# A change to a kernel

A Trainium2 kernel in raw Bass. Each change is traced through the code before it is run; then its result is given, and at the end why.

## The inputs

From the reference program:

~~~python
D_MODEL = 1024
BATCH = 1
SEQ = 256
DEPTH = 2
RNN_WIDTH = D_MODEL // 2
RNN_BLOCKS = 8
RNN_BLOCK = RNN_WIDTH // RNN_BLOCKS
CONV_WIDTH = 4
RGLRU_C = 8.0
ATTN_HEADS = 4
ATTN_HEAD_DIM = 64
ATTN_V_DIM = 2 * ATTN_HEAD_DIM
QK_WIDTH = ATTN_HEADS * 2 * ATTN_HEAD_DIM
ATTN_WIDTH = ATTN_HEADS * ATTN_V_DIM
ROPE_THETA = 10000.0
Q_BLOCK = 128
NEG_INF = -1e30
SSM_WIDTH = D_MODEL // 2
SSM_GROUP = 16
SSM_GROUPS = SSM_WIDTH // SSM_GROUP
SSM_STATE = 64
N_BRANCH = 3
IN_SPLITS = (RNN_WIDTH, 2 * RNN_WIDTH, 2 * RNN_WIDTH + QK_WIDTH, 2 * RNN_WIDTH + 2 * QK_WIDTH, 2 * RNN_WIDTH + 2 * QK_WIDTH + ATTN_WIDTH, 2 * RNN_WIDTH + 2 * QK_WIDTH + ATTN_WIDTH + SSM_WIDTH)
IN_COLS = IN_SPLITS[-1] + N_BRANCH * D_MODEL
N_GROUPS = 4
EXPERTS_PER_GROUP = 8
TOP_K_FINE = 2
EXPERT_FF = D_MODEL // 2
kernel_name = 'hybrid_rglru_diffattn_s5_hmoe'
~~~

The reference program's inputs, by name, type and shape:

~~~text
x: float32 [1, 256, 1024]
positions: int32 [1, 256]
mix_norm_g: float32 [2, 1024]
w_in: float32 [2, 1024, 6144]
conv_w: float32 [2, 4, 512]
conv_b: float32 [2, 512]
rg_wa: float32 [2, 8, 64, 64]
rg_ba: float32 [2, 512]
rg_wx: float32 [2, 8, 64, 64]
rg_bx: float32 [2, 512]
rg_lambda: float32 [2, 512]
lam_q1: float32 [2, 64]
lam_k1: float32 [2, 64]
lam_q2: float32 [2, 64]
lam_k2: float32 [2, 64]
subln_g: float32 [2, 128]
ssm_lambda_re: float32 [2, 32, 64]
ssm_lambda_im: float32 [2, 32, 64]
ssm_b_re: float32 [2, 32, 64, 16]
ssm_b_im: float32 [2, 32, 64, 16]
ssm_c_re: float32 [2, 32, 16, 64]
ssm_c_im: float32 [2, 32, 16, 64]
ssm_d: float32 [2, 32, 16]
ssm_log_dt: float32 [2, 32]
ssm_glu_w: float32 [2, 512, 512]
ssm_glu_b: float32 [2, 512]
proj_rnn: float32 [2, 512, 1024]
proj_attn: float32 [2, 512, 1024]
proj_ssm: float32 [2, 512, 1024]
w_out: float32 [2, 1024, 1024]
ffn_norm_g: float32 [2, 1024]
router_coarse_w: float32 [2, 1024, 4]
router_coarse_b: float32 [2, 4]
router_fine_w: float32 [2, 1024, 32]
router_fine_b: float32 [2, 32]
expert_w1: float32 [2, 4, 8, 1024, 512]
expert_w3: float32 [2, 4, 8, 1024, 512]
expert_w2: float32 [2, 4, 8, 512, 1024]
final_norm_g: float32 [1024]
~~~

## The kernel

This version passes the check below. Parts that the changes do not touch are left out, as marked.

~~~python
from contextlib import ExitStack
import concourse.bass as bass
from concourse import mybir
F32 = mybir.dt.float32
I32 = mybir.dt.int32
ALU = mybir.AluOpType
ACT = mybir.ActivationFunctionType
AX = mybir.AxisListType.X
ds = bass.ds
P = 128
DEPTH = 2
D = 1024
KD = D // P
SEQ = 256
TT = SEQ // P
W = 512
KW = W // P
GATE0 = 6 * W
HEADS = 4
HD = 64
HALF = HD // 2
JT = 16
NS = 64
GI = 16
NEXP = 32
PAIRS = NEXP // 2
SLOTS = 64
FF = 512
MAX_PASSES = SEQ // SLOTS
UNITS = 6
PAIR_UNITS = 12
UNIT = 2048
MIX_UNITS = 36
MIX_FILLS = MIX_UNITS // UNITS
C_ID, C_TRI, C_MASK, C_I64, C_I32, C_FREQ, C_LINIT, C_ONEM, C_I32M = 0, 128, 256, 384, 448, 480, 512, 514, 516
C_COLS = 548
R_DT, R_RE, R_IM, R_MIXG, R_FFNG, R_CW, R_CB, R_BA, R_BX, R_LAM, R_D, R_GLUB, R_SUB = (
    0, 16, 32, 48, 56, 64, 80, 84, 88, 92, 96, 100, 104)
R_ROWS = 105
LATE = 7
EARLY = 4 * (12 - LATE) - 15
PROJ_UNIT, GLU_UNIT, OUT_UNIT = (24, 28, 30), 26, 32
PARAM_ROWS = (
# ... lines 44 to 46 left out
N_ROWS = 1 + len(PARAM_ROWS)
N_PARAMS = 32
A_SMALL = 52, 136
BU_BANK = (4, 6, 4, 6, 4, 4, 4, 4)
MAGIC = 12582912.0
INV_2PI = 0.15915494309189535
PI = 3.141592502593994
PI_2A, PI_2B, PI_2C = 6.28125, 0.0019350051879882812, 3.0199159819567e-07
def mixer_units():
    units = []
    for c in (0, 5, 2, 3, 1, 4):
        units += [("in", c * W, kh) for kh in range(2)]
    for c in range(6):
        units += [("in", GATE0 + c * W, kh) for kh in range(2)]
    units += [("proj", 0, h) for h in range(2)]
    units += [("glu", 0, 0), ("glu", 1, 0)]
    units += [("proj", b, h) for b in (1, 2) for h in range(2)]
    units += [("out", h, kh) for h in range(2) for kh in range(2)]
    assert len(units) == MIX_UNITS
    return units
def hybrid_kernel(nc, a, consts, out):
    ctx = ExitStack()
    with ctx:
        def sb(name, shape, dt=F32):
            return ctx.enter_context(nc.sbuf_tensor(name, shape, dt))
        def sem(name):
            return ctx.enter_context(nc.semaphore(name))
        ring = sb("ring", [P, UNITS, UNIT])
        cst = sb("cst", [P, C_COLS])
# ... lines 76 to 103 left out
        wa = sb("wa", [P, KW, P])
        wx = sb("wx", [P, KW, P])
        bnat = sb("bnat", [P, 2, JT, 2 * GI])
        bmat = sb("bmat", [P, 2, KW, P])
        cdup = sb("cdup", [P, 2, KW, P])
# ... lines 109 to 112 left out
        rsn = sb("rsn", [P, TT, HALF])
        notreset = sb("notreset", [P, SEQ])
        small = sb("small", [P, 160])
# ... lines 116 to 119 left out
        passes = sb("passes", [P, 1], I32)
        passes_f = sb("passes_f", [P, 1])
        ones = sb("ones", [P, P])
        pos_i = sb("pos_i", [P, TT], I32)
        isreset = sb("isreset", [P, SEQ])
        ps = ctx.enter_context(nc.psum_tensor("ps", [P, 8, 512], F32))
# ... lines 126 to 128 left out
        rms_row = sb("rms_row", [P, SEQ])
        ident = cst[:, C_ID:C_ID + P]
        xe = work[:, 0, :].rearrange("p (k s) -> p k s", k=KD)
        ye = work[:, 1, :]
# ... lines 133 to 137 left out
        weighted = attn_o[:, :, P:2 * P]
        ring_ready = [sem(f"ring_ready{i}") for i in range(PAIR_UNITS)]
        unit_used = [sem(f"unit_used{i}") for i in range(PAIR_UNITS)]
        rows_ready, params_ready = sem("rows_ready"), sem("params_ready")
        arena_free = sem("arena_free")
        rotor_base, rotor_ready, rotor_used = sem("rotor_base"), sem("rotor_ready"), sem("rotor_used")
        pool_step = sem("pool_step")
        paced = sem("paced")
        start_ready = sem("start_ready")
        zeroed = sem("zeroed")
        out_ready = sem("out_ready")
        stored = sem("stored")
        layer_sems = []
        def lsem(name):
            s = sem(name)
            layer_sems.append(s)
            return s
        arrive = sem("arrive")
        release_pe, release_act = sem("release_pe"), sem("release_act")
        dve_step, act_step = lsem("dve_step"), lsem("act_step")
        dve_moe_step, act_moe_step = sem("dve_moe_step"), sem("act_moe_step")
        param_cols, col_copied = lsem("param_cols"), lsem("col_copied")
        raw_dt = lsem("raw_dt")
        b_turned, b_copied = lsem("b_turned"), lsem("b_copied")
        c_turned, c_copied = lsem("c_turned"), lsem("c_copied")
# ... lines 163 to 188 left out
        gather_done, xe_out, onehot_ready, weighted_ready = (
            sem("gather_done"), sem("xe_out"), sem("onehot_ready"), sem("weighted_ready"))
        ye_out = sem("ye_out")
        scat_done, scat_read = sem("scat_done"), sem("scat_read")
        rank_moved, layer_out, final_g_ready = sem("rank_moved"), sem("layer_out"), sem("final_g_ready")
        angle_ready, sine_ready = sem("angle_ready"), sem("sine_ready")
        final_in, final_out = sem("final_in"), sem("final_out")
        units = mixer_units()
        def unit(u):
            v = ring[:, u, :] if u < UNITS else arena[:, u - UNITS, :]
            return v.rearrange("p (k n) -> p k n", n=W)
        def mixer_fill(i, l, p0):
            return l * MIX_FILLS + p0 * PAIRS + i // UNITS
        def pair_fill(u, l, g):
            return (l + 1) * MIX_FILLS + g if u < UNITS else g
        def used_in_mixer(eng, i, l, p0):
            eng.wait_ge(unit_used[i % UNITS], mixer_fill(i, l, p0) + 2)
        def used_in_pair(eng, u, l, g):
            eng.wait_ge(unit_used[u], pair_fill(u, l, g) + 2)
        def doubling(eng, tc, tsn, n, power, t0, t1, j0, nj):
            er = pre[:, j0:j0 + nj, power, 0].unsqueeze(2).to_broadcast([P, nj, n])
            ei = pre[:, j0:j0 + nj, power, 1].unsqueeze(2).to_broadcast([P, nj, n])
            c, s = tc[:, :, 0:n], tsn[:, :, 0:n]
            yield eng.tensor_tensor(t0, c, er, ALU.mult)
            yield eng.tensor_tensor(t1, s, ei, ALU.mult)
            yield eng.tensor_tensor(tc[:, :, n:2 * n], t0, t1, ALU.subtract)
            yield eng.tensor_tensor(t0, c, ei, ALU.mult)
            yield eng.tensor_tensor(t1, s, er, ALU.mult)
            yield eng.tensor_tensor(tsn[:, :, n:2 * n], t0, t1, ALU.add)
        rotors = ((tcos[:, :, :], tsin[:, :, :]), tuple(stage[:, t, :].rearrange("p (j s) -> p j s", s=SEQ) for t in range(2)))
        block = ctx.enter_context(nc.Block())
        @block.gpsimd
        def _(pool):
            with pool.Fori(0, DEPTH) as l:
                steps = [0]
                def after(ins):
                    steps[0] += 1
                    ins.then_inc(pool_step, 1)
                    pool.wait_ge(pool_step, steps[0])
                pool.wait_ge(rotor_base, l + 1)
                for k in range(1, 4):
                    if k >= 2:
                        pool.wait_ge(rotor_used, l * 2 + k - 1)
                    pool.sem_inc(paced, 1)
                    tc, tsn = rotors[k % 2]
                    after(pool.tensor_copy(tc[:, :, 0:32], bcos[:, 4 * k:4 * k + 4, :]))
                    after(pool.tensor_copy(tsn[:, :, 0:32], bsin[:, 4 * k:4 * k + 4, :]))
                    for n in (5, 6, 7):
                        nj = min(4, SEQ >> n)
                        for j in range(0, 4, nj):
                            t0, t1 = (rotor_tmp[:, r, 0:nj << n].rearrange("p (j n) -> p j n", j=nj) for r in range(2))
                            for ins in doubling(pool, tc[:, j:j + nj], tsn[:, j:j + nj], 1 << n, n, t0, t1, 4 * k + j, nj):
                                after(ins)
                    pool.sem_inc(rotor_ready, 1)
                pool.sem_clear(pool_step)
        @block.sync
        def _(sp):
            w_in = a["w_in"].rearrange("l (kh k p) n -> l kh p k n", kh=2, p=P)
            w_out = a["w_out"].rearrange("l (kh k p) n -> l kh p k n", kh=2, p=P)
            proj = [a[n].rearrange("l (k p) n -> l p k n", p=P) for n in ("proj_rnn", "proj_attn", "proj_ssm")]
            glu = a["ssm_glu_w"].rearrange("l (h k p) n -> l h p k n", h=2, p=P)
            w1 = a["expert_w1"].rearrange("l g e (kh k p) f -> (l g e) kh p k f", kh=2, p=P)
            w3 = a["expert_w3"].rearrange("l g e (kh k p) f -> (l g e) kh p k f", kh=2, p=P)
            w2 = a["expert_w2"].rearrange("l g e (k p) n -> (l g e) p k n", p=P)
            def one(ap, l):
                v = ap[ds(l, 1)]
                names = " ".join("bcdef"[:len(v.shape) - 1])
                return v.rearrange(f"a {names} -> (a {names.split()[0]}) {' '.join(names.split()[1:])}")
            sp.dma_start(cst[:, :], consts).then_inc(start_ready, 16)
            sp.dma_start(x[:, :, :], a["x"].rearrange("b (t p) d -> (b p) t d", p=P)).then_inc(start_ready, 16)
            with nc.allow_non_contiguous_dma(reason="one position per partition"):
                sp.dma_start(pos_i[:, :], a["positions"].rearrange("b (t p) -> (b p) t", p=P)).then_inc(start_ready, 16)
            sp.dma_start(notreset[:, :].bitcast(I32), a["positions"].to_broadcast([P, SEQ])).then_inc(start_ready, 16)
            sp.wait_ge(zeroed, 1)
            with sp.Fori(0, DEPTH) as l:
                p0 = sp.value_load(passes[0:1, 0:1], min_val=0, max_val=MAX_PASSES * DEPTH)
                loads = [0]
                def load(dst, src):
                    loads[0] += 1
                    sp.dma_start(dst, src).then_inc(params_ready, 16)
                def rows(r, name, n):
                    v = a[name][ds(l, 1)]
                    names = "b c d"[:2 * len(v.shape) - 3]
                    sp.dma_start(raw[r:r + n, :], v.rearrange(f"a {names} -> (a {names})").rearrange("(n p) -> n p", p=P))\
                      .then_inc(rows_ready, 16)
                def fill(u, before, src, hold=False):
                    sp.wait_ge(unit_used[u], before + 1)
                    if hold:
                        sp.sem_inc(paced, 1)
                    src = src.rearrange("a p k n -> (a p) k n")
                    sp.dma_start(unit(u)[:, 0:src.shape[1], :], src).then_inc(ring_ready[u], 16)
                def mixer_units_from(first, end):
                    for i in range(first, end):
                        name, b, c = units[i]
                        if name == "in":
                            src = w_in[ds(l, 1), c, :, :, b:b + W]
                        elif name == "proj":
                            src = proj[b][ds(l, 1), :, :, c * W:(c + 1) * W]
                        elif name == "glu":
                            src = glu[ds(l, 1), b]
                        else:
                            src = w_out[ds(l, 1), c, :, :, b * W:(b + 1) * W]
                        fill(i % UNITS, mixer_fill(i, l, p0), src, hold=(i == 0))
                with nc.allow_non_contiguous_dma(reason="small parameters"):
                    sp.dma_start(ldt[:, :], a["ssm_log_dt"][ds(l, 1)].rearrange("a (j h) -> (a j) h", h=2)).then_inc(rows_ready, 16)
                    for row in PARAM_ROWS:
                        rows(*row)
                mixer_units_from(0, UNITS)
                with nc.allow_non_contiguous_dma(reason="small parameters"):
                    for n, name in enumerate(("ssm_b_re", "ssm_b_im")):
                        b = a[name][ds(l, 1)].rearrange("a (j h) n i -> (a h) n j i", h=2)
                        for h in range(2):
                            load(bnat[NS * h:NS * h + NS, n, :, GI * h:GI * h + GI], b[h])
                    for n, name in enumerate(("ssm_c_re", "ssm_c_im")):
                        c = a[name][ds(l, 1)].rearrange("a (k j h) i n -> (a j) h i k n", k=KW, h=2)
                        for j in range(4):
                            for h in range(2):
                                r = 32 * j + GI * h
                                load(cdup[r:r + GI, n, :, NS * h:NS * h + NS], c[j, h])
                    for t, name in ((wa, "rg_wa"), (wx, "rg_wx")):
                        g = a[name][ds(l, 1)].rearrange("a (k h) i j -> (a h) i k j", h=2)
                        for h in range(2):
                            load(t[64 * h:64 * h + 64, :, 64 * h:64 * h + 64], g[h])
                    for n, name in enumerate(("lam_q1", "lam_k1", "lam_q2", "lam_k2")):
                        load(lamv[:, n, :], a[name][ds(l, 1)].to_broadcast([P, HD]))
                    load(rbias[:, 0:4], a["router_coarse_b"][ds(l, 1)].to_broadcast([P, 4]))
                    load(rbias[:, 4:36], a["router_fine_b"][ds(l, 1)].to_broadcast([P, NEXP]))
                    load(rw[:, :, 0:4], a["router_coarse_w"][ds(l, 1)].rearrange("a (k p) n -> (a p) k n", p=P))
# ... lines 317 to 319 left out
                def fill_pair(p, i):
                    g = p * PAIRS + i
                    u = 0
                    for w in (w1, w3):
                        for kh in range(2):
                            for e in range(2):
                                if u == UNITS:
                                    sp.wait_ge(arena_free, l + 1)
                                    sp.sem_inc(paced, 1)
                                fill(u, pair_fill(u, l, g), w[ds(l * NEXP + i * 2 + e, 1), kh])
                                u += 1
                    for h in range(2):
                        for e in range(2):
                            fill(u, pair_fill(u, l, g), w2[ds(l * NEXP + i * 2 + e, 1), :, :, h * W:(h + 1) * W])
                            u += 1
                with sp.Fori(0, PAIRS) as i:
                    fill_pair(p0, i)
                sp.wait_ge(passes_sp, 1)
                sp.sem_clear(passes_sp)
                p1 = sp.value_load(passes[0:1, 0:1], min_val=0, max_val=MAX_PASSES * DEPTH)
                with sp.If(p0 + 1 < p1):
                    with sp.Fori(p0 + 1, p1) as p:
                        with sp.Fori(0, PAIRS) as i:
                            fill_pair(p, i)
            sp.wait_ge(layer_out, DEPTH)
            sp.dma_start(final_g, a["final_norm_g"].to_broadcast([P, D])).then_inc(final_g_ready, 16)
            sp.wait_ge(out_ready, 1)
            sp.dma_start(out.rearrange("b (t p) d -> (b p) t d", p=P), stage[:, :, :]).then_inc(stored, 16)
            sp.wait_ge(stored, 16)
        @block.tensor
        def _(pe):
            for u in range(PAIR_UNITS):
                pe.nop().then_inc(unit_used[u], 1)
            pe.wait_ge(start_ready, 64)
            pe.wait_ge(zeroed, 1)
            with pe.Fori(0, DEPTH) as l:
                p0 = pe.value_load(passes[0:1, 0:1], min_val=0, max_val=MAX_PASSES * DEPTH)
                pe.nop().then_inc(arrive, 1)
                pe.wait_ge(release_pe, 1)
                pe.sem_clear(release_pe)
                def turn_x(k0, k1):
                    for k in range(k0, k1):
                        for t in range(TT):
                            mm = pe.transpose(ps[:, k // 2, (k % 2) * SEQ + t * P:(k % 2) * SEQ + (t + 1) * P],
                                              x[:, t, k * P:(k + 1) * P], ident)
                    return mm
                def spread_rms(n):
                    pe.wait_ge(diag_ready, n)
                    pe.matmul(ps[:, 4, 0:SEQ], ones[:, :], attn_w[:, :], start=True, stop=True).then_inc(row_done, 1)
                turn_x(0, KD).then_inc(x_turned, 1)
                pe.wait_ge(raw_dt, 1)
                pe.transpose(ps[:, 6, 0:R_ROWS], raw[0:R_ROWS, :], ident[0:R_ROWS, 0:R_ROWS]).then_inc(param_cols, 1)
                spread_rms(1)
                def turn_bc():
                    pe.wait_ge(params_ready, (l + 1) * (16 * N_PARAMS))
                    for n in range(2):
                        for k in range(KW):
                            v = bnat[:, n, 4 * k:4 * k + 4, :].rearrange("p j c -> p (j c)")
                            mm = pe.transpose(ps[:, 4 + n, k * P:(k + 1) * P], v, ident)
                    mm.then_inc(b_turned, 1)
                    pe.wait_ge(col_copied, 1)
                    for n in range(2):
                        for k in range(KW):
                            mm = pe.transpose(ps[:, 6 + n, k * P:(k + 1) * P], cdup[:, n, k, :], ident)
                    mm.then_inc(c_turned, 1)
                def unit_ready(i):
                    pe.wait_ge(ring_ready[i % UNITS], (mixer_fill(i, l, p0) + 1) * 16)
                def in_part(c, kh, t):
                    i = 2 * c + kh
                    if t == 0:
                        if kh == 0 and c >= 2:
                            pe.wait_ge(chunk_out, c - 1)
                        unit_ready(i)
                    for k in range(4):
                        kk = 4 * kh + k
                        mm = pe.matmul(ps[:, 2 * (c % 2) + t, :], xT[:, kk, t * P:(t + 1) * P], unit(i % UNITS)[:, k, :],
                                       start=(kk == 0), stop=(kk == KD - 1))
                    if t == TT - 1:
                        mm.then_inc(unit_used[i % UNITS], 1)
                def in_half(c, kh):
                    for t in range(TT):
                        in_part(c, kh, t)
                def weights_first(bank, wt, m, k, yT, kk, last):
                    return pe.matmul(ps[:, bank + m // 2, (m % 2) * SEQ:(m % 2 + 1) * SEQ], wt[:, k, m * P:(m + 1) * P],
                                     yT[:, kk, :], start=(kk == 0), stop=(kk == last))
                def tile_T(c, m, bank):
                    for k in range(KD):
                        i = 2 * c + k // 4
                        mm = weights_first(bank, unit(i % UNITS), m, k % 4, xT, k, KD - 1)
                        if m == KW - 1 and k % 4 == 3:
                            mm.then_inc(unit_used[i % UNITS], 1)
                    return mm
                def in_half_T(c, h):
                    if h == 0:
                        if c >= 2:
                            pe.wait_ge(chunk_out, c - 1)
                        unit_ready(2 * c)
                        unit_ready(2 * c + 1)
                    for m in (2 * h, 2 * h + 1):
                        tile_T(c, m, 2 * (c % 2))
# ... lines 420 to 433 left out
                def turn_chunk(n):
                    if n == 0:
                        pe.wait_ge(rope_ready, 1)
                        pe.wait_ge(bu_read, 2)
                    else:
                        pe.wait_ge(turn_copied, n)
                    for k in range(KW):
                        for t in range(TT):
                            mm = pe.transpose(ps[:, 6 + k // 2, (k % 2) * SEQ + t * P:(k % 2) * SEQ + (t + 1) * P],
                                              qkv[:, t, n * W + k * P:n * W + (k + 1) * P], ident)
                    mm.then_inc(turned, 1)
                def rgate(n, wt):
                    if n == 0:
                        pe.wait_ge(conv_ready, 1)
                        pe.wait_ge(b_copied, 1)
                    else:
                        pe.wait_ge(c_copied, 1)
                    for k in range(KW):
                        mm = pe.matmul(ps[:, 4 + 2 * n + k // 2, (k % 2) * SEQ:(k % 2 + 1) * SEQ], wt[:, k, :],
                                       work[:, 0, k * SEQ:(k + 1) * SEQ], start=True, stop=True)
                    mm.then_inc(rgate_done, 1)
                def scores(n):
                    h, t = divmod(n, TT)
                    if n == 0:
                        pe.wait_ge(turn_copied, 2)
                        pe.wait_ge(bu_read, 4)
                    else:
                        pe.wait_ge(prob_in, n)
                    for c in range(2):
                        mm = pe.matmul(ps[:, 6 + c, 0:(t + 1) * P], qT[64 * c:64 * c + 64, h, t * P:(t + 1) * P],
                                       kT[64 * c:64 * c + 64, h, 0:(t + 1) * P], start=True, stop=True)
                    mm.then_inc(score_done, 1)
                def turn_w(n):
                    h, t = divmod(n, TT)
                    if n == 0:
                        pe.wait_ge(chunk_out, LATE)
                    pe.wait_ge(w_ready, n + 1)
                    for k in range(t + 1):
                        mm = pe.transpose(ps[:, 2, k * P:(k + 1) * P], attn_w[:, k * P:(k + 1) * P], ident)
                    mm.then_inc(wT_done, 1)
                def attend(n):
                    h, t = divmod(n, TT)
                    pe.wait_ge(wT_out, n + 1)
                    if n >= 1:
                        pe.wait_ge(o_out, n)
                    for k in range(t + 1):
                        mm = pe.matmul(ps[:, 3, 0:P], attn_wT[:, k, :], qkv[:, k, 2 * W + h * P:2 * W + (h + 1) * P],
                                       start=(k == 0), stop=(k == t))
                    mm.then_inc(o_done, 1)
# ... lines 483 to 500 left out
                def cy(k):
                    pe.wait_ge(s_ready, k + 1)
                    for q in range(4):
                        j = 4 * k + q
                        for n, (cm, w) in enumerate(((0, 0), (1, 1), (2, 2), (2, 3))):
                            mm = pe.matmul(ps[32 * q:32 * q + 32, 4, 0:SEQ], ccoef[:, cm, j, :],
                                           work[:, w, q * SEQ:(q + 1) * SEQ], start=(n == 0), stop=(n == 3))
                    mm.then_inc(y_done, 1)
# ... lines 509 to 590 left out
                def out_half(h, kh):
                    i = OUT_UNIT + 2 * h + kh
                    pe.wait_ge(proj_read, 5 + kh)
                    unit_ready(i)
                    wt = unit(i % UNITS)
                    for t in range(TT):
                        for k in range(4):
                            kk = 4 * kh + k
                            mm = pe.matmul(ps[:, 2 * h + t, :], xT[:, kk, t * P:(t + 1) * P], wt[:, k, :],
                                           start=(kk == 0), stop=(kk == KD - 1))
                    mm.then_inc(unit_used[i % UNITS], 1)
                def logits(h):
                    pe.wait_ge(xT_ready, 2 + h)
                    for t in range(TT):
                        for k in range(4 * h, 4 * h + 4):
                            mm = pe.matmul(ps[:, 6 + t, 0:36], xT[:, k, t * P:(t + 1) * P], rw[:, k, :],
                                           start=(k == 0), stop=(k == KD - 1))
                    return mm
# ... lines 609 to 624 left out
                pe.matmul(ps[:, 7, 64:96], ones[:, :], sel[:, 0, :], start=True, stop=False)
                pe.matmul(ps[:, 7, 64:96], ones[:, :], sel[:, 1, :], start=False, stop=True).then_inc(cum_done, 1)
                def gather(ready):
                    pe.wait_ge(onehot_ready, ready)
                    pe.wait_ge(xe_out, ready)
                    for k in range(KD):
                        for t in range(TT):
                            mm = pe.matmul(ps[:, 4 + k // 4, (k % 4) * P:(k % 4 + 1) * P], stage[:, t, k * P:(k + 1) * P],
                                           onehot[:, t, :], start=(t == 0), stop=(t == TT - 1))
                    mm.then_inc(gather_done, 1)
                def scatter(g):
                    for n in range(2 * TT):
                        h, t = divmod(n, TT)
                        pe.wait_ge(scat_read, g * (2 * TT) + n + 1)
                        pe.matmul(ps[:, 7 - n % 2, :], pgT[:, t * P:(t + 1) * P], ye[:, h * W:(h + 1) * W],
                                  start=True, stop=True).then_inc(scat_done, 1)
                pe.wait_ge(xn_ready, 1)
                gather((l + 1) + p0 * PAIRS)
                pe.wait_ge(blank_pair, 1)
                pe.wait_ge(passes_pe, 1)
                pe.sem_clear(passes_pe)
                p1 = pe.value_load(passes[0:1, 0:1], min_val=0, max_val=MAX_PASSES * DEPTH)
                with pe.Fori(p0, p1) as p:
                    with pe.Fori(0, PAIRS) as i:
                        g = p * PAIRS + i
                        pe.wait_ge(xe_out, g + (l + 2))
                        u = 0
                        for n in range(2):
# ... lines 653 to 678 left out
                        for h in range(2):
# ... lines 680 to 688 left out
                            u += 2
                pe.wait_ge(ye_out, p1 * PAIRS + 1)
                pe.wait_ge(pgT_out, p1 * PAIRS + 1)
                scatter(p1 * PAIRS + l)
        @block.scalar
        def _(act):
            act.wait_ge(start_ready, 64)
            act.wait_ge(zeroed, 1)
            act.nop().then_inc(xe_out, 1)
            act.nop().then_inc(ye_out, 1)
            act.nop().then_inc(pgT_out, 1)
            act.wait_ge(angle_ready, 1)
            act.activation(rsn[:, :, :], rsn[:, :, :], ACT.Sin).then_inc(sine_ready, 1)
            act.activation(rc[:, :, :], rc[:, :, :], ACT.Sin).then_inc(sine_ready, 1)
            with act.Fori(0, DEPTH) as l:
                p0 = act.value_load(passes[0:1, 0:1], min_val=0, max_val=MAX_PASSES * DEPTH)
                act.nop().then_inc(arrive, 1)
                act.wait_ge(release_act, 1)
                act.sem_clear(release_act)
                steps = [0]
                def after(ins):
                    steps[0] += 1
                    ins.then_inc(act_step, 1)
                    act.wait_ge(act_step, steps[0])
                def squares(c0, c1, s):
                    for t in range(TT):
                        after(act.activation(work[:, 3, c0:c1], x[:, t, c0:c1], ACT.Square, accum_out=small[:, s + t:s + t + 1]))
                def root(n, v, m):
                    act.wait_ge(var_ready, m)
                    act.activation(v, v, ACT.Sqrt).then_inc(root_ready, 1)
# ... lines 719 to 725 left out
                def serve(m, v, f):
                    act.wait_ge(fn_asked, m + 1)
                    act.activation(v, v, f).then_inc(fn_served, 1)
# ... lines 729 to 746 left out
                def turn_copy(n, dst):
                    act.wait_ge(turned, n + 1)
                    act.activation(dst, ps[:, 6:8, :].rearrange("p b (k s) -> p (b k) s", s=SEQ), ACT.Copy)\
                       .then_inc(turn_copied, 1)
# ... lines 751 to 782 left out
                def exponentials(n):
                    t = n % TT
                    act.wait_ge(prob_in, n + 1)
                    e, r = attn_e[:, n % 2], A_SMALL[n % 2]
                    for c in range(2):
                        ins = act.activation(e[:, c, 0:(t + 1) * P], e[:, c, 0:(t + 1) * P], ACT.Exp,
                                             bias=small[:, r + c:r + c + 1], scale=HD ** -0.5,
                                             accum_out=small[:, r + 2 + c:r + 3 + c])
                        after(ins)
                    act.nop().then_inc(prob_ready, 1)
                def late_chunk(j):
                    c, mh = LATE + j // 2, j % 2
                    if mh == 0:
                        act.wait_ge(late_done, j // 2 + 1)
                    else:
                        used_in_mixer(act, 2 * c + 1, l, p0)
                    k = (c - 6) * KW + 2 * mh
                    act.activation(gatesT[:, k:k + 2, :], ps[:, j % 2, :].rearrange("p (k s) -> p k s", s=SEQ),
                                   ACT.Sigmoid).then_inc(late_out, 1)
# ... lines 802 to 836 left out
                act.wait_ge(fn_asked, 5)
                act.activation(ro[:, 3, :, 8:12], ro[:, 3, :, 8:12], ACT.Exp).then_inc(fn_served, 1)
                act.wait_ge(fn_asked, 6)
                act.activation(small[:, 80:82], small[:, 80:82], ACT.Exp).then_inc(fn_served, 1)
                act.wait_ge(passes_act, 1)
                act.sem_clear(passes_act)
                p1 = act.value_load(passes[0:1, 0:1], min_val=0, max_val=MAX_PASSES * DEPTH)
                def gathered(n):
                    act.wait_ge(gather_done, n)
                    for k in range(KD):
                        ins = act.activation(xe[:, k, :], ps[:, 4 + k // 4, (k % 4) * P:(k % 4 + 1) * P], ACT.Copy,
                                             scale=col[:, R_FFNG + k:R_FFNG + k + 1])
                    ins.then_inc(xe_out, 1)
                gathered((l + 1) + p0 * PAIRS)
                with act.Fori(p0, p1) as p:
                    with act.Fori(0, PAIRS) as i:
                        g = p * PAIRS + i
                        used_in_pair(act, 3, l, g)
                        act.activation(sil, ps[:, 0, :], ACT.Silu).then_inc(silu_out, 1)
# ... lines 856 to 869 left out
        def _(dve):
            steps = [0]
            def after(ins):
                steps[0] += 1
                ins.then_inc(dve_step, 1)
                dve.wait_ge(dve_step, steps[0])
            def tt(o, i0, i1, op):
                after(dve.tensor_tensor(o, i0, i1, op))
            def tsc(o, i0, s1, s2, op0, op1=None):
                after(dve.tensor_scalar(o, i0, s1, s2, op0, op1) if op1 is not None
                      else dve.tensor_scalar(o, i0, s1, None, op0))
            def stt(o, i0, s, i1, op0, op1):
                after(dve.scalar_tensor_tensor(o, i0, s, i1, op0, op1))
            MUL, ADD, SUB, MAX, MIN, EQ = ALU.mult, ALU.add, ALU.subtract, ALU.max, ALU.min, ALU.is_equal
            def reduce_angle(th, kk, c):
                tsc(kk, th, INV_2PI, MAGIC, MUL, ADD)
                tsc(kk, kk, MAGIC, None, SUB)
                for part in (PI_2A, PI_2B, PI_2C):
                    stt(th, kk, -part, th, MUL, ADD)
                tsc(th, th, -PI, PI, MAX, MIN)
                stt(c, th, -1.0, th, MUL, MAX)
                tsc(c, c, -1.0, PI / 2, MUL, ADD)
            for v in (bnat, cdup, wa, wx):
                after(dve.memset(v[:], 0.0))
            after(dve.memset(xrT[:, :, 0:3], 0.0))
            after(dve.memset(ones[:, :], 1.0))
            after(dve.memset(passes_f[:, :], 0.0))
            after(dve.tensor_copy(passes[:, :], passes_f[:, :]))
            dve.nop().then_inc(zeroed, 1)
            dve.nop().then_inc(scat_read, 1)
            dve.nop().then_inc(scat_read, 1)
            dve.wait_ge(start_ready, 64)
            after(dve.tensor_copy(isreset[:, :], notreset[:, :].bitcast(I32)))
            tsc(isreset[:, :], isreset[:, :], 0.0, None, EQ)
            tsc(notreset[:, :], isreset[:, :], -1.0, None, ADD)
            after(dve.tensor_copy(small[:, 0:TT], pos_i[:, :]))
            for t in range(TT):
                tsc(rsn[:, t, :], cst[:, C_FREQ:C_FREQ + HALF], small[:, t:t + 1], None, MUL)
            kk = attn_w[:, 0:TT * HALF].rearrange("p (t e) -> p t e", t=TT)
            reduce_angle(rsn[:, :, :], kk, rc[:, :, :])
            dve.nop().then_inc(angle_ready, 1)
            dve.wait_ge(sine_ready, 2)
            with dve.Fori(0, DEPTH) as l:
                dve.wait_ge(arrive, 2)
                dve.sem_clear(arrive)
                for s in layer_sems:
                    dve.sem_clear(s)
                steps[0] = 0
                dve.nop().then_inc(release_pe, 1)
                dve.nop().then_inc(release_act, 1)
                p0 = dve.value_load(passes[0:1, 0:1], min_val=0, max_val=MAX_PASSES * DEPTH)
                dve.wait_ge(rows_ready, (l + 1) * (16 * N_ROWS))
                after(dve.tensor_copy(raw[0:16, :].rearrange("j (h n) -> j h n", h=2),
                                      ldt[:, :].unsqueeze(2).to_broadcast([16, 2, NS])))
                dve.nop().then_inc(raw_dt, 1)
                def normed(n, m, g0):
                    dve.wait_ge(ss_ready, n)
# ... lines 927 to 1032 left out
                def double(tc, tsn, n, power, t0, t1, j0, nj):
                    for ins in doubling(dve, tc, tsn, n, power, t0, t1, j0, nj):
                        after(ins)
# ... lines 1036 to 1041 left out
                def tables(k, tmp):
                    tc, tsn = rotors[k % 2]
                    after(dve.tensor_copy(tc[:, :, 0:32], bcos[:, 4 * k:4 * k + 4, :]))
                    after(dve.tensor_copy(tsn[:, :, 0:32], bsin[:, 4 * k:4 * k + 4, :]))
                    for n in (5, 6, 7):
                        t0, t1 = (tmp[:, r * 512:r * 512 + (4 << n)].rearrange("p (j n) -> p j n", j=4) for r in range(2))
                        double(tc, tsn, 1 << n, n, t0, t1, 4 * k, 4)
                def turn_in(m):
                    q = 2 * (m % 2)
                    dve.wait_ge(bu_done, m + 1)
                    bank = BU_BANK[m]
                    pr, pi = ps[:, bank:bank + 2, 0:SEQ], ps[:, bank:bank + 2, SEQ:2 * SEQ]
                    c, s = (v[:, q:q + 2, :] for v in rotors[m // 2 % 2])
                    w = [work[:, n, q * SEQ:(q + 2) * SEQ].rearrange("p (j s) -> p j s", j=2) for n in range(4)]
                    tt(w[0], pr, c, MUL)
                    tt(w[1], pi, s, MUL)
                    tt(w[2], pi, c, MUL)
                    tt(w[3], pr, s, MUL)
                    dve.nop().then_inc(bu_read, 1)
                def scans(k, n):
                    for q in range(4):
                        r = slice(q * SEQ, (q + 1) * SEQ)
                        m = MAG[:, 4 * k + q:4 * k + q + 1].to_broadcast([P, SEQ])
                        after(dve.tensor_tensor_scan(work[:, n + 1, r], m, work[:, n, r], 0.0, MUL, ADD))
                def recur_re(k):
                    tt(work[:, 0, :], work[:, 0, :], work[:, 1, :], ADD)
                    tt(work[:, 2, :], work[:, 2, :], work[:, 3, :], SUB)
                    scans(k, 0)
                def recur_im(k):
                    scans(k, 2)
                    c, s = (v.rearrange("p j s -> p (j s)") for v in rotors[k % 2])
                    tt(work[:, 0, :], work[:, 1, :], c, MUL)
                    tt(work[:, 2, :], work[:, 1, :], s, MUL)
                    tt(work[:, 1, :], work[:, 3, :], s, MUL)
                    tt(work[:, 3, :], work[:, 3, :], c, MUL)
                    dve.nop().then_inc(s_ready, 1)
                    if k < 2:
                        dve.nop().then_inc(rotor_used, 1)
                def y_out(k):
                    dve.wait_ge(y_done, k + 1)
                    stt(zT[:, k, :], uT[:, k, :], col[:, R_D + k:R_D + k + 1], ps[:, 4, 0:SEQ], MUL, ADD)
                    dve.nop().then_inc(y_read, 1)
# ... lines 1084 to 1087 left out
                def kws(v):
                    return v.rearrange("p (k s) -> p k s", k=KW)
# ... lines 1090 to 1104 left out
                def masked(n):
                    t = n % TT
                    dve.wait_ge(score_done, n + 1)
                    sc, e, r = ps[:, 6:8, 0:SEQ], attn_e[:, n % 2], A_SMALL[n % 2]
                    if t == 1:
                        after(dve.tensor_copy(e[:, :, 0:P], sc[:, :, 0:P]))
                    tt(e[:, :, t * P:(t + 1) * P], sc[:, :, t * P:(t + 1) * P],
                       mask.unsqueeze(1).to_broadcast([P, 2, P]), ADD)
                    after(dve.tensor_reduce(small[:, r:r + 2], e[:, :, 0:(t + 1) * P], AX, MAX))
                    tsc(small[:, r:r + 2], small[:, r:r + 2], -HD ** -0.5, None, MUL)
                    dve.nop().then_inc(prob_in, 1)
                def weights(n):
                    t = n % TT
                    e, r = attn_e[:, n % 2], A_SMALL[n % 2]
                    dve.wait_ge(prob_ready, n + 1)
                    after(dve.reciprocal(small[:, r + 4:r + 6], small[:, r + 2:r + 4]))
                    tt(small[:, r + 5:r + 6], small[:, r + 5:r + 6], small[:, 88:89], MUL)
                    if n >= 1:
                        dve.wait_ge(wT_done, n)
                    w = attn_w[:, 0:(t + 1) * P]
                    tsc(w, e[:, 0, 0:(t + 1) * P], small[:, r + 4:r + 5], None, MUL)
                    stt(w, e[:, 1, 0:(t + 1) * P], small[:, r + 5:r + 6], w, MUL, ADD)
                    dve.nop().then_inc(w_ready, 1)
                dve.wait_ge(chunk_out, 4)
                flat = work[:, 0, :], work[:, 1, :]
                for t in range(TT):
                    xx = qkv[:, t, 0:2 * W].rearrange("p (h c e) -> p h c e", c=2, e=HALF)
                    t0, t1 = (w.rearrange("p (h c e) -> p h c e", c=2, e=HALF) for w in flat)
                    cb, sbc = (v[:, t, :].unsqueeze(1).unsqueeze(1).to_broadcast([P, 4 * HEADS, 2, HALF]) for v in (rc, rsn))
                    tt(t0, xx, cb, MUL)
                    tt(t1, xx, sbc, MUL)
# ... lines 1136 to 1177 left out
                def gated(n):
                    b, h = divmod(n, 2)
                    used_in_mixer(dve, PROJ_UNIT[b] + h, l, p0)
                    bank = 2 * (n % 2)
                    gt = gatesT[:, b * KD + h * KW:b * KD + (h + 1) * KW, :]
                    mg = mT[:, h * KW:(h + 1) * KW, :]
                    prod = ps[:, bank:bank + 2, :].rearrange("p b (k s) -> p (b k) s", s=SEQ)
                    tt(mg if b == 0 else gt, prod, gt, MUL)
                    if b:
                        tt(mg if b == 1 else xT[:, h * KW:(h + 1) * KW, :], mg, gt, ADD)
                    dve.nop().then_inc(proj_read, 1)
# ... lines 1189 to 1215 left out
                def first_of_max(oh, v, n):
                    io, io_less = (cst[:, c:c + n].unsqueeze(1).to_broadcast([P, TT, n]) for c in (C_I32, C_I32M))
                    after(dve.tensor_reduce(m2, v, AX, MAX))
                    tt(oh, v, m2.unsqueeze(2).to_broadcast([P, TT, n]), EQ)
                    stt(oh, oh, -64.0, io, MUL, ADD)
                    after(dve.tensor_reduce(m3, oh, AX, MIN))
                    tt(oh, io_less, m3.unsqueeze(2).to_broadcast([P, TT, n]), EQ)
# ... lines 1223 to 1252 left out
                def one_hots(e0):
                    for e in range(2):
                        for t in range(TT):
                            ins = dve.tensor_scalar(onehot[:, t, e * SLOTS:(e + 1) * SLOTS], io64,
                                                    rank[:, t, ds(e0 + e, 1)], None, EQ)
                    return ins
                def weigh(e0):
                    for e in range(2):
                        for t in range(TT):
                            ins = dve.tensor_scalar(weighted[:, t, e * SLOTS:(e + 1) * SLOTS], io64,
                                                    rank[:, t, ds(e0 + e, 1)], gate[:, t, ds(e0 + e, 1)], EQ, MUL)
                    return ins
# ... lines 1265 to 1284 left out
                gt = gate[:, :, 0:NEXP]
                tt(gt, oh1, w1s.unsqueeze(2).to_broadcast([P, TT, NEXP]), MUL)
                tt(oh2, oh2, w2s.unsqueeze(2).to_broadcast([P, TT, NEXP]), MUL)
                tt(gt, gt, oh2, ADD)
                after(dve.tensor_copy(gate[:, :, NEXP:], gate[:, :, 0:2]))
                after(dve.memset(ye, 0.0))
                after(dve.memset(pgT, 0.0))
                dve.nop().then_inc(blank_pair, 1)
                weigh(0).then_inc(weighted_ready, 1)
                with dve.Fori(p0, p1) as p:
                    with dve.Fori(0, PAIRS) as i:
                        g = p * PAIRS + i
                        dve.wait_ge(gather_done, g + (l + 1))
                        one_hots(i * 2 + 2).then_inc(onehot_ready, 1)
                        dve.wait_ge(silu_out, g + 1)
# ... lines 1300 to 1313 left out
                for n in range(2 * TT):
                    h, t = divmod(n, TT)
                    dve.wait_ge(scat_done, (p1 * PAIRS + l) * (2 * TT) + n + 1)
                    xh = x[:, t, h * W:(h + 1) * W]
                    dve.tensor_tensor(xh, ps[:, 7 - n % 2, :], xh, ADD).then_inc(scat_read, 1)
                dve.wait_ge(scat_read, (p1 * PAIRS + l + 1) * (2 * TT) + 2)
                dve.nop().then_inc(layer_out, 1)
            done = steps[0]
            after(dve.tensor_copy(small[:, 90:91], ones[:, 0:1]))
            dve.nop().then_inc(final_in, 1)
            dve.wait_ge(final_out, 2)
            tsc(small[:, 2:4], small[:, 0:2], 1.0 / D, 1e-6, MUL, ADD)
            dve.nop().then_inc(final_in, 1)
            dve.wait_ge(final_out, 3)
            after(dve.reciprocal(small[:, 4:6], small[:, 2:4]))
# ... lines 1329 to 1349 left out
def kernel(**inputs):
# ... lines 1351 to 1356 left out
    for name, v in inputs.items():
# ... lines 1358 to 1361 left out
        aps[name] = nc.dram_tensor("in_" + name, v.shape, _mybir.dt.from_np(v.dtype), kind="ExternalInput").ap()
    arrays["consts"] = constants()
    consts = nc.dram_tensor("consts", (P, C_COLS), F32, kind="ExternalInput").ap()
    out = nc.dram_tensor("result", (1, SEQ, D), F32, kind="ExternalOutput").ap()
# ... lines 1366 to 1368 left out
~~~

## The check

Each version is built for the chip and then run in the instruction-level simulator with its race detector on. The run must end, and the outputs must be finite and agree with the reference within bounds. A version can fail by a data race, a semaphore race, a deadlock, NaN or inf, wrong values, a read of memory that it has not written, or a refusal by the build. The simulator fills memory that was never written with NaN and refuses most reads of bytes that still belong to an earlier tile.

## Change 1, to the kernel above

~~~diff
--- before.py
+++ after.py
@@ -143,7 +143,7 @@
         rotor_base, rotor_ready, rotor_used = sem("rotor_base"), sem("rotor_ready"), sem("rotor_used")
         pool_step = sem("pool_step")
         paced = sem("paced")
-        start_ready = sem("start_ready")
+        pos_ready = sem("pos_ready")
         zeroed = sem("zeroed")
         out_ready = sem("out_ready")
         stored = sem("stored")
@@ -152,8 +152,9 @@
             s = sem(name)
             layer_sems.append(s)
             return s
-        arrive = sem("arrive")
-        release_pe, release_act = sem("release_pe"), sem("release_act")
+        router_over, cleared = sem("router_over"), sem("cleared")
+        x_loaded = sem("x_loaded")
+        blocks_zeroed = sem("blocks_zeroed")
         dve_step, act_step = lsem("dve_step"), lsem("act_step")
         dve_moe_step, act_moe_step = sem("dve_moe_step"), sem("act_moe_step")
         param_cols, col_copied = lsem("param_cols"), lsem("col_copied")
@@ -219,6 +220,9 @@
         block = ctx.enter_context(nc.Block())
         @block.gpsimd
         def _(pool):
+            for v in (bnat, cdup, wa, wx):
+                ins = pool.memset(v[:], 0.0)
+            ins.then_inc(blocks_zeroed, 1)
             with pool.Fori(0, DEPTH) as l:
                 steps = [0]
                 def after(ins):
@@ -241,6 +245,11 @@
                                 after(ins)
                     pool.sem_inc(rotor_ready, 1)
                 pool.sem_clear(pool_step)
+                pool.wait_ge(router_over, 3)
+                pool.sem_clear(router_over)
+                for s in layer_sems:
+                    pool.sem_clear(s)
+                pool.sem_inc(cleared, 1)
         @block.sync
         def _(sp):
             w_in = a["w_in"].rearrange("l (kh k p) n -> l kh p k n", kh=2, p=P)
@@ -254,11 +263,11 @@
                 v = ap[ds(l, 1)]
                 names = " ".join("bcdef"[:len(v.shape) - 1])
                 return v.rearrange(f"a {names} -> (a {names.split()[0]}) {' '.join(names.split()[1:])}")
-            sp.dma_start(cst[:, :], consts).then_inc(start_ready, 16)
-            sp.dma_start(x[:, :, :], a["x"].rearrange("b (t p) d -> (b p) t d", p=P)).then_inc(start_ready, 16)
+            sp.dma_start(cst[:, :], consts).then_inc(x_loaded, 16)
+            sp.dma_start(x[:, :, :], a["x"].rearrange("b (t p) d -> (b p) t d", p=P)).then_inc(x_loaded, 16)
             with nc.allow_non_contiguous_dma(reason="one position per partition"):
-                sp.dma_start(pos_i[:, :], a["positions"].rearrange("b (t p) -> (b p) t", p=P)).then_inc(start_ready, 16)
-            sp.dma_start(notreset[:, :].bitcast(I32), a["positions"].to_broadcast([P, SEQ])).then_inc(start_ready, 16)
+                sp.dma_start(pos_i[:, :], a["positions"].rearrange("b (t p) -> (b p) t", p=P)).then_inc(pos_ready, 16)
+            sp.dma_start(notreset[:, :].bitcast(I32), a["positions"].to_broadcast([P, SEQ])).then_inc(pos_ready, 16)
             sp.wait_ge(zeroed, 1)
             with sp.Fori(0, DEPTH) as l:
                 p0 = sp.value_load(passes[0:1, 0:1], min_val=0, max_val=MAX_PASSES * DEPTH)
@@ -294,6 +303,7 @@
                     for row in PARAM_ROWS:
                         rows(*row)
                 mixer_units_from(0, UNITS)
+                sp.wait_ge(blocks_zeroed, 1)
                 with nc.allow_non_contiguous_dma(reason="small parameters"):
                     for n, name in enumerate(("ssm_b_re", "ssm_b_im")):
                         b = a[name][ds(l, 1)].rearrange("a (j h) n i -> (a h) n j i", h=2)
@@ -341,7 +351,7 @@
                     with sp.Fori(p0 + 1, p1) as p:
                         with sp.Fori(0, PAIRS) as i:
                             fill_pair(p, i)
-            sp.wait_ge(layer_out, DEPTH)
+            sp.wait_ge(layer_out, DEPTH + 1)
             sp.dma_start(final_g, a["final_norm_g"].to_broadcast([P, D])).then_inc(final_g_ready, 16)
             sp.wait_ge(out_ready, 1)
             sp.dma_start(out.rearrange("b (t p) d -> (b p) t d", p=P), stage[:, :, :]).then_inc(stored, 16)
@@ -350,13 +360,12 @@
         def _(pe):
             for u in range(PAIR_UNITS):
                 pe.nop().then_inc(unit_used[u], 1)
-            pe.wait_ge(start_ready, 64)
+            pe.wait_ge(x_loaded, 32)
             pe.wait_ge(zeroed, 1)
             with pe.Fori(0, DEPTH) as l:
                 p0 = pe.value_load(passes[0:1, 0:1], min_val=0, max_val=MAX_PASSES * DEPTH)
-                pe.nop().then_inc(arrive, 1)
-                pe.wait_ge(release_pe, 1)
-                pe.sem_clear(release_pe)
+                pe.wait_ge(cleared, l + 1)
+                pe.wait_ge(layer_out, l + 1)
                 def turn_x(k0, k1):
                     for k in range(k0, k1):
                         for t in range(TT):
@@ -365,6 +374,7 @@
                     return mm
                 def spread_rms(n):
                     pe.wait_ge(diag_ready, n)
+                    pe.wait_ge(xe_out, (l + 1) + p0 * PAIRS)
                     pe.matmul(ps[:, 4, 0:SEQ], ones[:, :], attn_w[:, :], start=True, stop=True).then_inc(row_done, 1)
                 turn_x(0, KD).then_inc(x_turned, 1)
                 pe.wait_ge(raw_dt, 1)
@@ -643,6 +653,7 @@
                 pe.wait_ge(blank_pair, 1)
                 pe.wait_ge(passes_pe, 1)
                 pe.sem_clear(passes_pe)
+                pe.nop().then_inc(router_over, 1)
                 p1 = pe.value_load(passes[0:1, 0:1], min_val=0, max_val=MAX_PASSES * DEPTH)
                 with pe.Fori(p0, p1) as p:
                     with pe.Fori(0, PAIRS) as i:
@@ -692,7 +703,7 @@
                 scatter(p1 * PAIRS + l)
         @block.scalar
         def _(act):
-            act.wait_ge(start_ready, 64)
+            act.wait_ge(x_loaded, 32)
             act.wait_ge(zeroed, 1)
             act.nop().then_inc(xe_out, 1)
             act.nop().then_inc(ye_out, 1)
@@ -702,9 +713,8 @@
             act.activation(rc[:, :, :], rc[:, :, :], ACT.Sin).then_inc(sine_ready, 1)
             with act.Fori(0, DEPTH) as l:
                 p0 = act.value_load(passes[0:1, 0:1], min_val=0, max_val=MAX_PASSES * DEPTH)
-                act.nop().then_inc(arrive, 1)
-                act.wait_ge(release_act, 1)
-                act.sem_clear(release_act)
+                act.wait_ge(cleared, l + 1)
+                act.wait_ge(layer_out, l + 1)
                 steps = [0]
                 def after(ins):
                     steps[0] += 1
@@ -840,6 +850,7 @@
                 act.activation(small[:, 80:82], small[:, 80:82], ACT.Exp).then_inc(fn_served, 1)
                 act.wait_ge(passes_act, 1)
                 act.sem_clear(passes_act)
+                act.nop().then_inc(router_over, 1)
                 p1 = act.value_load(passes[0:1, 0:1], min_val=0, max_val=MAX_PASSES * DEPTH)
                 def gathered(n):
                     act.wait_ge(gather_done, n)
@@ -889,8 +900,6 @@
                 tsc(th, th, -PI, PI, MAX, MIN)
                 stt(c, th, -1.0, th, MUL, MAX)
                 tsc(c, c, -1.0, PI / 2, MUL, ADD)
-            for v in (bnat, cdup, wa, wx):
-                after(dve.memset(v[:], 0.0))
             after(dve.memset(xrT[:, :, 0:3], 0.0))
             after(dve.memset(ones[:, :], 1.0))
             after(dve.memset(passes_f[:, :], 0.0))
@@ -898,26 +907,24 @@
             dve.nop().then_inc(zeroed, 1)
             dve.nop().then_inc(scat_read, 1)
             dve.nop().then_inc(scat_read, 1)
-            dve.wait_ge(start_ready, 64)
+            dve.nop().then_inc(cleared, 1)
+            dve.nop().then_inc(layer_out, 1)
+            dve.wait_ge(x_loaded, 32)
+            dve.wait_ge(pos_ready, 32)
             after(dve.tensor_copy(isreset[:, :], notreset[:, :].bitcast(I32)))
             tsc(isreset[:, :], isreset[:, :], 0.0, None, EQ)
             tsc(notreset[:, :], isreset[:, :], -1.0, None, ADD)
-            after(dve.tensor_copy(small[:, 0:TT], pos_i[:, :]))
+            after(dve.tensor_copy(small[:, 8:8 + TT], pos_i[:, :]))
             for t in range(TT):
-                tsc(rsn[:, t, :], cst[:, C_FREQ:C_FREQ + HALF], small[:, t:t + 1], None, MUL)
+                tsc(rsn[:, t, :], cst[:, C_FREQ:C_FREQ + HALF], small[:, 8 + t:9 + t], None, MUL)
             kk = attn_w[:, 0:TT * HALF].rearrange("p (t e) -> p t e", t=TT)
             reduce_angle(rsn[:, :, :], kk, rc[:, :, :])
             dve.nop().then_inc(angle_ready, 1)
             dve.wait_ge(sine_ready, 2)
             with dve.Fori(0, DEPTH) as l:
-                dve.wait_ge(arrive, 2)
-                dve.sem_clear(arrive)
-                for s in layer_sems:
-                    dve.sem_clear(s)
+                p0 = dve.value_load(passes[0:1, 0:1], min_val=0, max_val=MAX_PASSES * DEPTH)
+                dve.wait_ge(cleared, l + 1)
                 steps[0] = 0
-                dve.nop().then_inc(release_pe, 1)
-                dve.nop().then_inc(release_act, 1)
-                p0 = dve.value_load(passes[0:1, 0:1], min_val=0, max_val=MAX_PASSES * DEPTH)
                 dve.wait_ge(rows_ready, (l + 1) * (16 * N_ROWS))
                 after(dve.tensor_copy(raw[0:16, :].rearrange("j (h n) -> j h n", h=2),
                                       ldt[:, :].unsqueeze(2).to_broadcast([16, 2, NS])))
@@ -1290,6 +1297,7 @@
                 after(dve.memset(ye, 0.0))
                 after(dve.memset(pgT, 0.0))
                 dve.nop().then_inc(blank_pair, 1)
+                dve.nop().then_inc(router_over, 1)
                 weigh(0).then_inc(weighted_ready, 1)
                 with dve.Fori(p0, p1) as p:
                     with dve.Fori(0, PAIRS) as i:
@@ -1318,8 +1326,8 @@
                     dve.tensor_tensor(xh, ps[:, 7 - n % 2, :], xh, ADD).then_inc(scat_read, 1)
                 dve.wait_ge(scat_read, (p1 * PAIRS + l + 1) * (2 * TT) + 2)
                 dve.nop().then_inc(layer_out, 1)
-            done = steps[0]
-            after(dve.tensor_copy(small[:, 90:91], ones[:, 0:1]))
+            dve.wait_ge(cleared, DEPTH + 1)
+            steps[0] = 0
             dve.nop().then_inc(final_in, 1)
             dve.wait_ge(final_out, 2)
             tsc(small[:, 2:4], small[:, 0:2], 1.0 / D, 1e-6, MUL, ADD)
~~~

### Trace

1. Hunks in order.
- `start_ready` is replaced by `pos_ready` and `x_loaded`. `arrive`, `release_pe` and `release_act` are replaced by `router_over` and `cleared`. `blocks_zeroed` is new. Net: one more semaphore.
- Pool zeroes bnat, cdup, wa and wx. At each layer's end Pool waits `router_over`, clears it and `layer_sems`, and increments `cleared`.
- SP: the four start DMAs are split 32/32. SP waits `blocks_zeroed` before the parameter loads and `layer_out` at DEPTH + 1.
- PE: start wait, layer entry wait, a new `xe_out` wait in `spread_rms`, and a `router_over` increment.
- ACT: the same start and entry waits, and a `router_over` increment.
- DVE: the four memsets go, initial `cleared` and `layer_out` increments appear, the position scratch moves to small 8:10, the entry is shorter, a `router_over` increment follows `blank_pair`, and the final part waits `cleared` and resets `steps`.

2. Start counts. `x_loaded` gets 16 + 16 = 32 from cst and x, and `pos_ready` gets 32 from pos_i and notreset. PE and ACT wait `x_loaded` 32; PE then reads x and cst, and ACT reads x. ACT reads rsn and rc only after `angle_ready`, which DVE raises after `dve.wait_ge(pos_ready, 32)`. Both full totals are awaited, so no partial DMA count is mistaken for completion.

3. Pool memsets. Is one increment on the wx memset enough for bnat? The Trainium skill's GPSIMD page says each core serves its own 16 partitions, takes its instructions in turn, and an instruction completes when all eight cores have signalled. The last memset's completion therefore follows every core's earlier shares. The warning there concerns reading partitions that another core wrote, which a memset does not do. `sp.wait_ge(blocks_zeroed, 1)` stands before the first `load(bnat...)`, and PE reads through `params_ready`. The operands are SBUF, legal for Pool. `zeroed` still covers xrT, ones and passes.

4. Layer 0 entry. DVE raises `cleared` to 1 and `layer_out` to 1. PE and ACT wait l + 1 = 1 on both. DVE waits `cleared` 1, its own increment. Then `raw_dt` and the rest start from 0. No cycle.

5. Clear, l = 0. Could a layer semaphore still be in use when Pool clears? Pool needs 3 increments, one from each of PE, ACT and DVE. PE's comes after its waits on `xn_ready`, `blank_pair` and `passes_pe`. ACT's comes after its sixth serve and `passes_act`. DVE's comes after the gate arithmetic, whose last operations go through `after`, and after `blank_pair`. Is ACT's last `fn_served` increment possibly in flight? DVE needs that exponential for the gate values before its own increment, though its wait is unprinted. `cum_done` feeds the rank in the same way. After these points the printed work uses `gather_done`, `onehot_ready`, `xe_out`, `silu_out`, `scat_read` and `weighted_ready`, of which the printed declarations or l-dependent targets show cumulative counts; separate `dve_moe_step` and `act_moe_step` exist outside the list.

6. `router_over` reuse. Pool clears it after 3 and then increments `cleared` to 2. Each of PE, ACT and DVE waits `cleared` 2 at l = 1 before reaching its next increment, so no increment can fall before the clear. For `cleared`, 1 comes from DVE, 2 and 3 from Pool. Can Pool's increment satisfy the wait for 1? Pool's first depends on DVE's `router_over`, later in DVE's order. The waits have a single possible meaning.

7. x across layers. At l = 1, PE's `turn_x` and ACT's `squares` read x. DVE increments `layer_out` to 2 after `dve.wait_ge(scat_read, (p1 * PAIRS + l + 1) * (2 * TT) + 2)`, that is, after the last add completed. Both engines wait 2. SP's final wait is 3: 1 + two layers. That matches.

8. Removed ordering: DVE used to wait for ACT's arrival, and PE was released behind it. Which ACT work can now outlive layer l? The candidate is the gather after the last pair, whose evacuation `gathered` reads banks 4 and 5 and col, and writes xe (work row 0). The `xe_out` total at the start of layer l is 1 (nop) + l (one per earlier layer) + p0 * 16 = (l + 1) + p0 * PAIRS, exactly the new wait. At l = 0 it is 1; at l = 1 with p0 = 4 it is 66 = 1 + 1 + 64. So bank 4 is written by `spread_rms`, and later bank 5 by `turn_bc`, only after the last evacuation. `turn_x` writes banks 0 to 3 and the parameter transpose bank 6. Bank 0's last silu read precedes the last pair's product and hence `ye_out`, the scatter and `layer_out`.

9. col. The parameter transpose comes before `spread_rms`, so it does not wait `xe_out`. Its result goes to col, while the last `gathered` reads `col[:, R_FFNG + k...]`. Could the new columns be copied early? If ACT copies, it does so behind its wait on `layer_out`. Either way, order holds if `gathered` precedes ACT's final `ye_out` or `pgT_out` work, which the scatter awaits. PE's gather for the next pair must come before that pair's product, and ACT's order lies in the omitted part of the pair loop. The printed lines neither prove a race nor exclude one.

10. Other DVE writes early in a layer. `raw[0:16]` is read by PE in the layer before, long finished because PE's scatter is complete. work is written by DVE only in later stages that consume ACT results, and ACT's next `squares` stands behind `gathered` in its strict FIFO. pgT and ye were read by scatters that DVE has awaited.

11. passes. PE, ACT and DVE load p0 before the `cleared` wait. The value was written in the preceding router, signalled by `passes_pe` and `passes_act`. Its next write is in the following router, downstream of `x_turned` and the squares, which follow those loads. p1 loads follow the new nops but precede the pair work that the layer's end awaits.

12. Pool's rotors. Pool reaches the clear after k = 3 and waits for the router. It returns for `rotor_base` 2, raised by DVE only in layer 1. The router does not need Pool beyond the tables already produced. No deadlock. The stage buffer is rewritten after DVE's `rotor_base`, past the last scatter.

13. Final part. Pool's last clear zeroes `dve_step`; `dve.wait_ge(cleared, DEPTH + 1)` waits 3 and `steps[0] = 0` matches. The removed copy and `done` had no printed reader. ACT's final squares seem to signal through `final_out` (2, one per t), not `act_step`; that code is omitted. x is ready since DVE awaited `scat_read` before `final_in`.

14. small 8:10. DVE writes the positions and reads them through awaited steps before `angle_ready`; ACT's first accumulations come after its Sin activations. Nothing unwritten is read: both the copy and its readers were renamed.

15. Weighing. No fault follows from the printed lines. The riskiest new access is PE's bank 4 write beside ACT's last gather evacuation, closed by `pe.wait_ge(xe_out, (l + 1) + p0 * PAIRS)`. The residual risk is col against that evacuation, or an unseen layer semaphore used after the router, which would be B or C. The forecast is a pass.

Verdict before the run: it passes the check (chance of passing: 70 in 100).

### Result

The version read memory that it had not written, or went out of bounds.

~~~text
RuntimeError: Attempt to read data for sbuf tensor small (id: 41) accessed memory that's uninitialized
~~~

## Trying a fix

The message names the tensor `small` and a read of bytes never written; 41 is only the tensor's id, and no column or instruction is given. `dve_step` is a layer semaphore. Before the layer loop DVE raises it 18 times through `after`: 4 for `xrT`, `ones` and `passes`, 4 for the position copies, 2 for `rsn`, 8 in `reduce_angle`. The old entry cleared `layer_sems` before `steps[0] = 0`. The change moved that clear to Pool, after the router, but kept the reset, so in layer 0 the count starts at 18 against targets from 1 and the waits pass early. A result in `small` is then signalled before it lands, likely in the left-out `normed`. The semaphore must be zero at that reset, and it can be made so before the loop. DVE can clear it there, all 18 increments awaited; the final part already resets behind `cleared`.

~~~diff
--- before.py
+++ after.py
@@ -922,4 +922,5 @@
             dve.nop().then_inc(angle_ready, 1)
             dve.wait_ge(sine_ready, 2)
+            dve.sem_clear(dve_step)
             with dve.Fori(0, DEPTH) as l:
                 p0 = dve.value_load(passes[0:1, 0:1], min_val=0, max_val=MAX_PASSES * DEPTH)
~~~

With `dve_step` at 0 when layer 0 resets `steps`, each wait again covers its own instruction. The clear follows the last awaited increment on the same engine, and Pool's later clears stand behind DVE's `router_over`, so no new semaphore race is expected. ACT has no `after` before its loop. What remains are faults this one hid: a left-out reader of `small[:, 90:91]`, the `col` overlap, or a layer semaphore used after the router. Chance of passing: 72 in 100.

The patched version passed the check.

The run confirms that zeroing `dve_step` before the loop was enough, though the patched version was not run on a chip. It does not show which read of `small` failed; `normed` was a guess at left-out lines. The patch cures the fault and gives up no overlap or part of the change. "4 for the position copies" is imprecise: they are two `tensor_copy` and two `tensor_scalar` instructions. None of the three hidden risks in the forecast showed.

## Why change 1 failed

The rule comes from the code: `after` waits for its own `steps[0]`, so its semaphore must be 0 whenever `steps[0]` is set to 0. Before the change, DVE's own clearing of `layer_sems` at the entry of every layer, the first included, protected the reset.

A chip could be harmed: the Trainium skill's "VectorE: DVE Perf Modes" states that DRAIN does not make a same-engine read-after-write safe and that a `[P,1]` statistic used as the very next instruction's scalar operand is read stale without a semaphore.

The trace in hindsight. Step 4 went wrong: "Then `raw_dt` and the rest start from 0." It assumed this of every layer semaphore without counting what DVE does before the loop. Step 13 checked exactly this pairing of clear and `steps[0] = 0`, but only for the final part, where Pool's last clear does precede it. No step asked which clear pairs with the reset at l = 0.

The printed diff shows it: the loop `for s in layer_sems:` with `dve.sem_clear(s)` disappears just before a kept `steps[0] = 0`, and Pool's replacement stands after its layer-0 work.

Step 14's "Nothing unwritten is read" held only for the position scratch, whose waits before the loop start from a true 0. Step 15's "No fault follows from the printed lines" was false too, since the early `after` calls, the removed clearing loop and the kept reset are all printed. The possible races left open in steps 9 and 15 have no support from a run; their lines are unchanged in the patched version, which passed.

To carry over. When clearing a step semaphore moves from a loop's start to its end, count what the code before the loop has already added, and check that the software counter's reset meets a value of 0 on the first trip.
